# A change to a kernel

A Trainium2 kernel in Tile for eight cores. Each change is traced through the code before it is run; then its result is given, and at the end why.

## The inputs

From the reference program:

~~~python
D_MODEL = 1024
BATCH = 1
SEQ = 512
DEPTH = 1
CHUNK = 64
HEAD_DIM = 64
N_BRANCH = 4
BRANCH_WIDTH = D_MODEL // N_BRANCH
CONV_WIDTH = 3
SC_WIDTH = BRANCH_WIDTH
SB_HEADS = BRANCH_WIDTH // HEAD_DIM
SB_WIDTH = SB_HEADS * HEAD_DIM
SB_BLOCK = 128
RW_HEADS = BRANCH_WIDTH // HEAD_DIM
RW_WIDTH = RW_HEADS * HEAD_DIM
RW_DECAY_LORA = 64
RW_A_LORA = 64
RW_GATE_LORA = 128
RW_GN_EPS = 64e-5
RW_DECAY_SCALE = math.exp(-0.5)
SG_GROUPS = 4
SG_WIDTH = BRANCH_WIDTH
SG_GROUP_WIDTH = SG_WIDTH // SG_GROUPS
SG_CHUNK = 128
D_FF = ((8 * D_MODEL // 3 + 127) // 128) * 128
RMS_EPS = 1e-6
LN_EPS = 1e-5
SC_OFF = 0
SB_OFF = SC_OFF + 3 * SC_WIDTH
RW_OFF = SB_OFF + 3 * SB_WIDTH
RW_COLS = 3 * RW_WIDTH + RW_DECAY_LORA + RW_A_LORA + RW_GATE_LORA
SG_OFF = RW_OFF + RW_COLS
GATE_OFF = SG_OFF + 2 * SG_WIDTH
IN_COLS = GATE_OFF + N_BRANCH * D_MODEL
kernel_name = "hybrid_gated_parallel_streaming_encoder"
~~~

The reference program's inputs, by name, type and shape, before any split over the cores:

~~~text
x: bfloat16 [1, 512, 1024]
mix_norm_g: bfloat16 [1, 1024]
w_in: bfloat16 [1, 1024, 7168]
gate_b: bfloat16 [1, 4096]
sc_conv_w: bfloat16 [1, 3, 256]
sc_out: bfloat16 [1, 256, 1024]
sb_out: bfloat16 [1, 256, 1024]
rw_mu: bfloat16 [1, 1024]
rw_w0: bfloat16 [1, 256]
rw_w2: bfloat16 [1, 64, 256]
rw_a0: bfloat16 [1, 256]
rw_a2: bfloat16 [1, 64, 256]
rw_g2: bfloat16 [1, 128, 256]
rw_k_k: bfloat16 [1, 256]
rw_k_a: bfloat16 [1, 256]
rw_r_k: bfloat16 [1, 4, 64]
rw_gn_g: bfloat16 [1, 256]
rw_gn_b: bfloat16 [1, 256]
rw_out: bfloat16 [1, 256, 1024]
sg_ln_g: bfloat16 [1, 256]
sg_ln_b: bfloat16 [1, 256]
sg_w: bfloat16 [1, 4, 128, 128]
sg_b: bfloat16 [1, 4, 128]
sg_out: bfloat16 [1, 256, 1024]
w_o: bfloat16 [1, 1024, 1024]
ffn_norm_g: bfloat16 [1, 1024]
w_up: bfloat16 [1, 1024, 5632]
ffn_conv_w: bfloat16 [1, 3, 5632]
w_down: bfloat16 [1, 2816, 1024]
final_norm_g: bfloat16 [1024]
~~~

## The kernel

This version passes the check below. Parts that the changes do not touch are left out, as marked.

~~~python
from concourse import mybir
import concourse.bass as bass
import numpy as np
import ml_dtypes
AF = mybir.ActivationFunctionType
ALU = mybir.AluOpType
BF = mybir.dt.bfloat16
F32 = mybir.dt.float32
I32 = mybir.dt.int32
G8 = [list(range(8))]
def input_shard_spec():
    hd = ("core_a", "core_b")
    return {
        "rw_w0": (None, hd), "rw_a0": (None, hd), "rw_k_k": (None, hd), "rw_k_a": (None, hd),
        "rw_gn_g": (None, hd), "rw_gn_b": (None, hd), "rw_r_k": (None, hd, None),
        "sc_conv_w": (None, None, hd), "rw_w2": (None, None, hd), "rw_a2": (None, None, hd),
        "rw_g2": (None, None, hd), "sc_out": (None, None, hd), "sb_out": (None, None, hd),
        "rw_out": (None, None, hd), "sg_out": (None, None, hd),
    }
def _consts():
# ... lines 21 to 28 left out
    parts = {
        "ident": (p == c128),
        "tril": (c128 >= p),
# ... lines 32 to 39 left out
    for k, v in parts.items():
        off[k] = (o, v.shape[1])
        o += v.shape[1]
        cols.append(v.astype(np.float32))
# ... lines 44 to 53 left out
    for s in range(2):
        for qb in range(2):
            q = s * 256 + qb * 128 + np.arange(128)[:, None]
            mneg[s, :, qb, :] = np.where(kk < q, 0.0, -30000.0)
# ... lines 58 to 60 left out
def kernel(tc, ins, outs):
# ... lines 62 to 69 left out
    V, A, P, T, SP = nc.vector, nc.scalar, nc.gpsimd, nc.tensor, nc.sync
# ... lines 71 to 75 left out
    with tc.sbuf_pool(name="sb", bufs=1) as pool:
        MAIN = ("w_o", "w_u", "w_d", "evA", "evB", "evD", "evK", "evV", "evS", "evM", "mt", "gfn", "gfin", "xr",
                "pf", "wsc", "wsg", "wsb", "wrw", "hT", "cb", "cf", "cI", "nhalf", "dmy")
        XS = ("xt0", "xt1", "xh", "jk", "xn0", "xn1", "xnh")
        YS = ("aT", "ath", "akp", "acr", "aat", "gth", "mg0", "mg1", "mg2", "mg3", "mga1", "mga3")
        p1ctx = tc.sbuf_pool(name="ph1", bufs=1)
        cur = [p1ctx.__enter__()]
        xctx = tc.sbuf_pool(name="phx", bufs=1)
        poolX = xctx.__enter__()
        poolY = [None]
        late = [False]
        def tl(shape, dt, name, tag=None, bufs=1):
            if not late[0] and any(name.startswith(m) for m in MAIN):
                p_ = pool
            elif name in XS:
                p_ = poolX
            elif name in YS:
                p_ = poolY[0]
            else:
                p_ = cur[0]
            if tag is None:
                return p_.tile(shape, dt, name=name)
            return p_.tile(shape, dt, name=name, tag=tag, bufs=bufs)
        xt = [tl([128, 1024], BF, f"xt{i}") for i in range(2)]
        xh = tl([2, 1024], BF, "xh")
        p128 = tl([10, 128], BF, "p128")
        p64 = tl([7, 64], BF, "p64")
# ... lines 103 to 111 left out
        A.activation(dmy0[:], nhalf[:, 0:1], AF.Tanh)
        A.dma_start(out=p128[2:10, :], in_=ins["mix_norm_g"][0].rearrange("(r c) -> r c", c=128))
        A.dma_start(out=cI[:], in_=cb_t[:, 0:128])
        A.dma_start(out=p128[0:2, :], in_=ins["rw_mu"][0, 768:1024].rearrange("(r c) -> r c", c=128))
        for n_, r_ in (("rw_w0", 3), ("rw_a0", 4), ("rw_k_k", 5), ("rw_k_a", 6)):
            P.dma_start(out=p64[r_:r_ + 1, :], in_=ins[n_][:, :])
        for i in range(2):
            SP.dma_start(out=xt[i][:], in_=ins["x"][0, bass.ds(s * 256 + i * 128, 128), :])
        SP.dma_start(out=xh[:], in_=ins["x"][0, bass.ds(s * 254, 2), :])
        SP.dma_start(out=p64[0:3, :], in_=ins["rw_mu"][0, 0:768].rearrange("(g c) -> g c", g=3)[:, bass.ds(h * 64, 64)])
        def C(k):
            o, n = off[k]
            return cI[:] if k == "ident" else cb[:, o - 128:o - 128 + n]
        ident = cI[:]
        rst, pairm, i64f, idf = cf[:, 0:128], cf[:, 128:256], cf[:, 256:320], cf[:, 320:448]
        wv = ins["w_in"].rearrange("o (k p) c -> p (o k) c", p=128)
        w_wag = tl([128, 8, 256], BF, "w_wag")
        w_r = tl([128, 8, 3, 64], BF, "w_r")
        w_a = tl([128, 8, 3, 64], BF, "w_a")
        w_q = tl([128, 8, 3, 64], BF, "w_q")
        def ld64(dst, base, g):
            SP.dma_start(out=dst[:, :, g, :], in_=wv[:, :, bass.ds(base + g * 256 + h * 64, 64)])
        for q_ in range(2):
            SP.dma_start(out=w_wag[:, 4 * q_:4 * q_ + 4, :], in_=wv[:, 4 * q_:4 * q_ + 4, 2304:2560])
        SP.dma_start(out=flg[:], in_=flag_t[bass.ds(s, 1), :, :].rearrange("o p c -> (o p) c"))
        SP.dma_start(out=cf[:], in_=cf_t[:, :])
        ld64(w_r, 1536, 1)
        wl = tl([128, 64], BF, "wl")
        SP.dma_start(out=wl[0:64, :], in_=ins["rw_w2"][0, :, :])
        SP.dma_start(out=wl[64:128, :], in_=ins["rw_a2"][0, :, :])
        ld64(w_r, 1536, 0)
        ld64(w_r, 1536, 2)
        SP.dma_start(out=cb[:], in_=cb_t[:, 128:])
        wg2 = tl([128, 64], BF, "wg2")
        SP.dma_start(out=wg2[:], in_=ins["rw_g2"][0, :, :])
        SP.dma_start(out=p64b[0:1, :], in_=ins["rw_r_k"][0, :, :])
        SP.dma_start(out=p64b[1:2, :], in_=ins["rw_gn_g"][:, :])
        SP.dma_start(out=p64b[2:3, :], in_=ins["rw_gn_b"][:, :])
        SP.dma_start(out=p64b[3:6, :], in_=ins["sc_conv_w"][0, :, :])
        SP.dma_start(out=pgb[:], in_=ins["gate_b"][0].rearrange("(b r) -> b r", b=4)[:, bass.ds(h * 256, 256)])
        for g_ in (1, 0, 2):
# ... lines 153 to 158 stand in the diff
        w_su = tl([128, 8, 128], BF, "w_su")
        SP.dma_start(out=w_sv[:], in_=wv[:, :, 2816:3072])
        SP.dma_start(out=w_su[:], in_=wv[:, :, bass.ds(2560 + gp * 128, 128)])
        sgw = tl([128, 2, 128], BF, "sgw")
        SP.dma_start(out=sgw[:], in_=ins["sg_w"][0, bass.ds(gp * 2, 2), :, :].rearrange("g t s -> t g s"))
        sgg = tl([128, 128], BF, "sgg")
        sgb = tl([128, 128], BF, "sgb")
        SP.dma_start(out=sgg[:], in_=ins["sg_ln_g"][0, bass.ds(gp * 128, 128)].partition_broadcast(128))
        SP.dma_start(out=sgb[:], in_=ins["sg_ln_b"][0, bass.ds(gp * 128, 128)].partition_broadcast(128))
        sbs = tl([128, 128], BF, "sbs")
# ... lines 169 to 177 stand in the diff
                t_ = tl([128, 2, 256], BF, "w" + n_)
                SP.dma_start(out=t_[:], in_=ins[n_][0, :, :].rearrange("(g p) d -> p g d", p=128))
            else:
                t_ = tl([64, 4, 256], BF, "w" + n_)
                SP.dma_start(out=t_[:], in_=ins[n_][0, :, :].rearrange("(g p) d -> p g d", p=64))
# ... lines 183 to 187 left out
        for v_ in range(2):
            SP.dma_start(out=pf[:, v_, :], in_=ins["ffn_conv_w"][0][:, bass.ds(v_ * 2816 + pid * 352, 352)])
        SP.dma_start(out=pfn[:], in_=ins["ffn_norm_g"][0].rearrange("(r c) -> r c", c=128))
        for hf in range(2):
            SP.dma_start(out=xr[64 * hf:64 * hf + 64, :], in_=ins["x"][0, bass.ds(pid * 64, 64), hf * 512:hf * 512 + 512])
            SP.dma_start(out=gfin[64 * hf:64 * hf + 64, :], in_=ins["final_norm_g"][hf * 512:hf * 512 + 512].partition_broadcast(64))
        bulk = []
        def bulk_load(out_, in_):
            d = SP.dma_start(out=out_, in_=in_)
# ... lines 197 to 199 left out
            bulk.append(d)
# ... lines 201 to 206 left out
        for v_ in range(2):
            for q_ in range(4):
                bulk_load(w_u[:, 2 * q_:2 * q_ + 2, v_, :], wuv[:, 2 * q_:2 * q_ + 2, bass.ds(v_ * 2816 + pid * 352, 352)])
        w_d = []
        wdv = ins["w_down"][0].rearrange("(r q) d -> q r d", r=8)
        def load_wd(m_):
# ... lines 213 to 216 left out
            w_d.append(t_)
# ... lines 218 to 222 left out
        evA = tl([64, 8, 256], BF, "evA")
# ... lines 224 to 228 left out
        P.memset(mt[:], 0.0)
        psctx = tc.psum_pool(name="ps", bufs=1)
# ... lines 231 to 246 stand in the diff
        hka = tl([128, 2], F32, "hka")
        def small_params():
            V.tensor_scalar(out=om128[:], in0=q128[:, 0:2], scalar1=-1.0, scalar2=1.0, op0=ALU.mult, op1=ALU.add)
            V.tensor_scalar(out=om64[:], in0=q64[:, 0:3], scalar1=-1.0, scalar2=1.0, op0=ALU.mult, op1=ALU.add)
            V.tensor_scalar(out=hwa[:], in0=q64[:, 3:5], scalar1=0.5, scalar2=None, op0=ALU.mult)
            V.tensor_scalar(out=hka[:, 0:1], in0=q64[:, 6:7], scalar1=0.5, scalar2=None, op0=ALU.mult)
            V.tensor_scalar(out=hka[:, 1:2], in0=q64[:, 6:7], scalar1=-0.5, scalar2=1.0, op0=ALU.mult, op1=ALU.add)
        hgb = tl([128, 8], F32, "hgb")
        def late_params():
            prb = pst([128, 6], BF, "tp", 1)
            T.transpose(prb[0:64, :], p64b[:], ident[0:6, 0:6])
            T.transpose(prb[64:128, :], p64b[:], ident[0:6, 0:6])
            V.tensor_copy(q64[:, 7:13], prb[:])
            pgt = pst([128, 2, 4], BF, "tp", 1)
            for j_ in range(2):
                T.transpose(pgt[:, j_, :], pgb[:, j_ * 128:j_ * 128 + 128], ident[0:4, 0:4])
            V.tensor_scalar(out=hgb[:].rearrange("p (b j) -> p j b", j=2), in0=pgt[:], scalar1=0.5, scalar2=None, op0=ALU.mult)
# ... lines 264 to 268 left out
        hT = tl([128, 8, 258], BF, "hT")
        ss = [tl([128, 1], F32, f"ss{i}") for i in range(3)]
        rs = [tl([128, 1], F32, f"rs{i}") for i in range(3)]
# ... lines 272 to 274 left out
        V.scalar_tensor_tensor(out=junk()[:], in0=xt[0][:], scalar=1.0, in1=xt[0][:], op0=ALU.mult, op1=ALU.mult, accum_out=ss[0][:])
        A.activation(junk()[:], xt[1][:], AF.Square, accum_out=ss[1][:])
        A.activation(junk()[0:2, :], xh[:], AF.Square, accum_out=ss[2][0:2, :])
        pwm = pst([128, 512], F32, "pj", 2)
# ... lines 279 to 306 stand in the diff
        yctx = tc.sbuf_pool(name="phy", bufs=1)
        poolY[0] = yctx.__enter__()
        def proj128(w, col, c0, n, tag, bufs):
            ps = pst([128, n], F32, tag, bufs)
            for k in range(8):
                T.matmul(ps[:], lhsT=w[:, k, col:col + 128], rhs=hT[:, k, c0:c0 + n], start=(k == 0), stop=(k == 7))
            return ps
        def projPC(w, g, c0, n, tag, bufs):
            ps = pst([128, n], F32, tag, bufs)
            for k in range(8):
                for j in range(2):
                    T.matmul(ps[64 * j:64 * j + 64, :], lhsT=w[:, k, g, :], rhs=hT[:, k, c0 + 128 * j:c0 + 128 * j + n],
                             start=(k == 0), stop=(k == 7))
            return ps
# ... lines 321 to 329 stand in the diff
            return t1
        def lerp_b(ps, t1, n, mu, dt, name):
            z = tl([128, n], dt, name)
            V.scalar_tensor_tensor(out=z[:], in0=ps[:, 0:n], scalar=mu, in1=t1[:], op0=ALU.mult, op1=ALU.add)
            return z
# ... lines 335 to 339 left out
                    fn(i, slice(64 * j, 64 * j + 64))
# ... lines 341 to 357 stand in the diff
            cb2 = tl([128, 128], F32, "cb2")
            V.scalar_tensor_tensor(out=cb2[:], in0=cx[:, 1:129], scalar=q64[:, 11:12], in1=ca[:], op0=ALU.mult, op1=ALU.add)
            yield
            cc3 = tl([128, 128], F32, "cc3")
            V.scalar_tensor_tensor(out=cc3[:], in0=cx[:, 0:128], scalar=q64[:, 10:11], in1=cb2[:], op0=ALU.mult, op1=ALU.add)
            yield
            ya_ = tl([64, 256], BF, "ya_")
            for j in range(2):
                J = slice(64 * j, 64 * j + 64)
                V.tensor_tensor(out=ya_[:, 128 * j:128 * j + 128], in0=ps_b[J, 2:130], in1=cc3[J, :], op=ALU.mult)
            yield
            cc.remote_dma_broadcast_einops(evA[:], ya_[:], remote_sem=semA, repeat="R p f -> S p R f")
            cc.wait_inc(semA, 16, acquire=[evA[:]])
            yield
        def branch_d():
            GC = float(np.sqrt(2 / np.pi))
            hd = tl([128, 8, 128], BF, "hd")
# ... lines 375 to 402 stand in the diff
            tu = tl([128, 128], F32, "gut")
            A.activation(tu[:], au[:], AF.Tanh, scale=GC)
# ... lines 405 to 410 left out
            rv = tl([128, 1], F32, "rv")
            rsq_pool(rv[:], ba_[:, 1:2], 4e-5, 1)
            gu = tl([128, 128], F32, "gug")
            V.scalar_tensor_tensor(out=gu[:], in0=tu[:], scalar=1.0, in1=zu[:], op0=ALU.add, op1=ALU.mult)
            pw_ = pst([128, 2, 128], BF, "tp", 1)
            for g_ in range(2):
                T.transpose(pw_[:, g_, :], sgw[:, g_, :], ident)
            yield
            wT = tl([128, 2, 128], BF, "wT")
            V.tensor_tensor(out=wT[:], in0=pw_[:], in1=C("tril").unsqueeze(1).to_broadcast([128, 2, 128]), op=ALU.mult)
            yield
            vn = tl([128, 128], F32, "vn")
            V.tensor_scalar(out=vn[:], in0=gv[:, bass.ds(gp * 128, 128)], scalar1=ba_[:, 0:1], scalar2=rv[:], op0=ALU.subtract, op1=ALU.mult)
            yield
            vn2 = tl([128, 128], F32, "vn2")
            P.tensor_tensor(out=vn2[:], in0=vn[:], in1=sgg[:], op=ALU.mult)
            vl = tl([128, 128], BF, "vl")
            P.tensor_tensor(out=vl[:], in0=vn2[:], in1=sgb[:], op=ALU.add)
            yield
            pmx = pst([128, 128], F32, "tp", 1)
            for g_ in range(2):
                T.matmul(pmx[64 * g_:64 * g_ + 64, :], lhsT=vl[:, 64 * g_:64 * g_ + 64], rhs=wT[:, g_, :], start=True, stop=True)
            yield
            mx = tl([128, 128], F32, "mx")
            V.tensor_tensor(out=mx[:], in0=pmx[:], in1=sbs[:], op=ALU.add)
# ... lines 436 to 438 left out
            cc.remote_dma_broadcast_einops(evD[:], yd[:], remote_sem=semD, repeat="R p f -> S p R f")
# ... lines 440 to 452 stand in the diff
            yield
# ... lines 454 to 456 left out
            pgb = pst([128, 2, 128], F32, "pj", 2)
            for j in range(2):
                T.matmul(pgb[64 * j:64 * j + 64, 0, :], lhsT=wg2[:], rhs=sg[:, 128 * j:128 * j + 128], start=True, stop=True)
            T.matmul(pgb[:, 1, :], lhsT=C("bones"), rhs=rkr[:], start=True, stop=True)
            yield
            gs = tl([128, 128], F32, "gs")
# ... lines 463 to 469 stand in the diff
            yield
        def branch_t():
            vsel = tl([128, 4, 64], BF, "vsel")
            aT = tl([128, 4, 256], BF, "aT")
            th, cR, at = {}, {}, {}
            def scores(qb):
                psc = pst([128, 512], F32, "at", 1)
                T.matmul(psc[:], lhsT=ident, rhs=mneg[:, qb * 512:qb * 512 + 512], start=True, stop=False)
                T.matmul(psc[:], lhsT=st_["qT"][:, 128 * qb:128 * qb + 128], rhs=evK[:, bass.ds(2 * h, 2), :], start=False, stop=True)
                return psc
            def keep(qb, psc):
                th[qb] = tl([128, 512], F32, "ath", "ath", 2)
                A.activation(th[qb][:], psc[:], AF.Tanh, scale=0.5)
            def kp(qb):
# ... lines 484 to 491 stand in the diff
                    P.tensor_tensor(out=at[qb][:, hf * 256:hf * 256 + 256], in0=cR[qb][:, 1 + hf * 256:257 + hf * 256], in1=cR[qb][:, hf * 256:hf * 256 + 256], op=ALU.subtract)
            def trn(qb):
                pat = pst([128, 4, 128], BF, "tp", 1)
                for kb in range(4):
                    T.transpose(pat[:, kb, :], at[qb][:, kb * 128:kb * 128 + 128], ident)
                return pat
# ... lines 498 to 514 stand in the diff
            A.copy(aT[:, :, 0:128], pa0[:])
            diff(1)
            P.tensor_copy(vsel[:].rearrange("p (a b) c -> p a (b c)", a=2), evV[:, bass.ds(2 * h, 2), :])
# ... lines 518 to 522 left out
            pyb = pst([64, 256], F32, "at", 1)
# ... lines 524 to 533 left out
        def branch_G():
            prev = None
# ... lines 536 to 545 stand in the diff
            prev()
            yield
        def zmm(b_, nm, ev, tags):
            pz_ = []
            evr = ev[:].rearrange("p (h s) f -> p h s f", s=2)
            for dt in range(2):
                pzz = pst([128, 256], F32, *tags)
                if nm == "sg_out":
                    for c_ in range(2):
                        for g_ in range(2):
                            T.matmul(pzz[:, 128 * c_:128 * c_ + 128], lhsT=wo_[nm][:, g_, dt * 128:dt * 128 + 128],
                                     rhs=evr[:, 2 * g_ + c_, bass.ds(s, 1), :], start=(g_ == 0), stop=(g_ == 1))
                else:
                    for g_ in range(4):
                        T.matmul(pzz[:], lhsT=wo_[nm][:, g_, dt * 128:dt * 128 + 128],
                                 rhs=evr[:, g_, bass.ds(s, 1), :], start=(g_ == 0), stop=(g_ == 3))
                pz_.append(pzz)
            return pz_
        def zmul(b_, pz_):
            t_ = tl([128, 2, 256], F32, f"mg{b_}", "ath", 2)
            for dt in range(2):
                V.scalar_tensor_tensor(out=t_[:, dt, :], in0=gth[:, b_, dt, :], scalar=1.0, in1=pz_[dt][:], op0=ALU.add, op1=ALU.mult)
            return t_
        def zadd(b_, x_, y_):
            n_ = tl([128, 2, 256], F32, f"mga{b_}", "acr", 2)
# ... lines 571 to 573 left out
        gens = {"a": branch_a(), "d": branch_d(), "g": branch_g(), "t": branch_t(), "G": branch_G()}
        def fill(spec):
            for c_ in spec:
                if c_ != " ":
                    next(gens[c_])
        ps_wa = proj128(w_wag, 0, 1, 257, "pj", 2)
        t1wa = lerp_a(ps_wa, 256, om128[:, 0:1], "zwa")
        zwa = lerp_b(ps_wa, t1wa, 256, q128[:, 0:1], BF, "zwa")
        fill("d")
        ps_k = projPC(w_r, 1, 1, 129, "pj", 2)
        tw = tl([64, 256], BF, "tw")
# ... lines 585 to 593 stand in the diff
            T.matmul(pslw[64 * j:64 * j + 64, :], lhsT=wl[0:64, :], rhs=tw[:, 128 * j:128 * j + 128], start=True, stop=True)
# ... lines 595 to 597 left out
        A.activation(kq[:], zk[:], AF.Square, scale=q64[:, 5:6])
        kx = tl([128, 128], F32, "kx")
        V.tensor_scalar(out=kx[:], in0=zk[:], scalar1=q64[:, 5:6], scalar2=None, op0=ALU.mult)
        thw = tl([128, 128], F32, "thw")
        tha = tl([128, 128], F32, "tha")
        A.activation(thw[:], pslw[:], AF.Tanh, scale=0.5, bias=hwa[:, 0:1])
# ... lines 604 to 610 stand in the diff
        rk = tl([128, 2], F32, "rk")
        P.tensor_tensor(out=rk[:], in0=xs[:], in1=nhalf[:, 0:2], op=ALU.pow)
        lw = tl([128, 128], F32, "lw")
        V.tensor_scalar(out=lw[:], in0=thw[:], scalar1=-CW, scalar2=-CW, op0=ALU.mult, op1=ALU.add)
        L = tl([128, 2, 64], F32, "L")
        V.tensor_tensor_scan(out=L[:].rearrange("p a b -> p (a b)"), data0=rst, data1=lw[:], initial=0.0, op0=ALU.mult, op1=ALU.add)
# ... lines 617 to 619 left out
        V.tensor_scalar(out=nag[:], in0=tha[:], scalar1=-0.5, scalar2=-0.5, op0=ALU.mult, op1=ALU.add)
        kms = tl([128, 128], F32, "kms")
        A.activation(kms[:], tha[:], AF.Identity, scale=hka[:, 0:1], bias=hka[:, 1:2])
        km = tl([128, 128], F32, "km")
        P.tensor_tensor(out=km[:], in0=zk[:], in1=kms[:], op=ALU.mult)
        t1r = lerp_a(ps_r, 128, om64[:, 0:1], "zr")
        A.activation(E1[:, :, 1:65], L[:], AF.Exp)
        En = tl([128, 2, 64], F32, "En")
        A.activation(En[:], L[:], AF.Exp, scale=-1.0)
        zr = lerp_b(ps_r, t1r, 128, q64[:, 0:1], F32, "zr")
# ... lines 630 to 636 stand in the diff
        V.tensor_tensor(out=kn[:], in0=kx[:], in1=pkn[:], op=ALU.mult)
        ar = tl([128, 2, 2, 64], BF, "ar")
        V.tensor_tensor(out=ar[:, :, 0, :], in0=v2(kn), in1=E1[:, :, 0:64], op=ALU.mult)
        bn = tl([128, 128], F32, "bn")
        V.tensor_tensor(out=bn[:], in0=kn[:], in1=nag[:], op=ALU.mult)
        bt = tl([128, 2, 64], BF, "bt")
        V.tensor_tensor(out=bt[:], in0=v2(bn), in1=En[:], op=ALU.mult)
        V.tensor_tensor(out=ar[:, :, 1, :], in0=v2(zr), in1=E1[:, :, 1:65], op=ALU.mult)
        qT = tl([64, 256], BF, "qT")
        kTs = tl([64, 256], BF, "kTs")
        A.copy(kTs[:], ps_qk[64:128, :])
        A.mul(qT[:], ps_qk[0:64, :], 0.125)
        Ec = tl([128, 2, 64], F32, "Ec")
        for i in range(2):
            A.activation(Ec[:, i, :], L[:, i, :], AF.Exp, scale=-1.0, bias=L[:, i, 63:64])
        st_["qT"], st_["zr"], st_["km"] = qT, zr, km
        ps_va = pst([128, 2, 64], F32, "at", 1)
# ... lines 654 to 660 stand in the diff
        q4(lambda i, J: T.matmul(pA[J, i, 0:2, :], lhsT=bt[J, i, :], rhs=ar[J, i, :, :], start=True, stop=True))
# ... lines 662 to 664 left out
        for i in range(2):
            P.tensor_copy(PT[:, i, 1, :], C("i64"))
# ... lines 667 to 671 left out
        vs = tl([128, 128], BF, "vs")
# ... lines 673 to 678 stand in the diff
        zv = lerp_b(ps_v, t1v, 128, q64[:, 2:3], BF, "zv")
        st_["zv"] = zv
        V.tensor_tensor(out=RX[:, :, 2, :], in0=pX[:], in1=bc2(C("xof")), op=ALU.mult)
        V.tensor_tensor(out=AM[:, 0, :, :], in0=pA[:, 0, 1:4, :],
                        in1=C("m4")[:, 64:256].rearrange("p (a b) -> p a b", a=3), op=ALU.mult)
# ... lines 684 to 686 left out
        i64 = C("i64")
# ... lines 688 to 692 left out
        for st in range(4):
            last = st == 3
            pa = pst([128, 2, 2, 64], F32, "rw", 2)
# ... lines 696 to 701 left out
            PT2 = tl([128, 2, 2, 64], BF, f"PT{st + 1}", "PTt_", 2)
            if not last:
                Pn2 = tl([128, 2, 64], BF, f"Pn{st + 1}", "Pnt_", 2)
# ... lines 705 to 707 left out
            PT, Pn = PT2, Pn2
# ... lines 709 to 732 stand in the diff
        q4(lambda i, J: T.matmul(pRN[i][J, :, :], lhsT=PT[J, i, 1, :], rhs=RX[J, i, :, :], start=True, stop=True))
        NT = tl([128, 2, 64], BF, "NT")
        V.tensor_copy(NT[:], pNT[:])
# ... lines 736 to 742 stand in the diff
        q4(lambda i, J: T.matmul(pR1[J, i, :, :], lhsT=NT[J, i, :], rhs=RN[J, i, 0:2, :], start=True, stop=True))
        N2 = tl([128, 2, 64], BF, "N2")
# ... lines 745 to 756 stand in the diff
        PTt = tl([128, 2, 64], BF, "PTt")
# ... lines 758 to 764 stand in the diff
        pQ = [pst([128, 128], F32, tg_, nb_) for tg_, nb_ in (("rw", 2), ("rw", 2), ("rw2", 1), ("rwA", 1))]
# ... lines 766 to 781 left out
                V.tensor_copy(SP_[Jc[c + 1], c + 1, :], pQ[c][Jc[c + 1], :])
# ... lines 783 to 793 stand in the diff
        cc.remote_dma_broadcast_einops(evS[:], sE[:], remote_sem=semS, repeat="R p f -> S p R f")
        cc.wait_inc(semS, 16, acquire=[evS[:]])
        pH = pst([128, 2, 64], F32, "rw", 2)
# ... lines 797 to 803 left out
        for c in range(4):
            j, i = cji[c]
            J = Jc[c]
            T.matmul(pY[i][J, :], lhsT=AM[J, i, 0, :], rhs=WU[J, i, 1, :], start=True, stop=False)
# ... lines 808 to 817 stand in the diff
            j, i = cji[c]
# ... lines 819 to 823 left out
        for i in range(2):
# ... lines 825 to 837 stand in the diff
        V.scalar_tensor_tensor(out=y1[:], in0=pyt[:].rearrange("p a b -> p (a b)"), scalar=q64[:, 8:9], in1=st_["bob"][:], op0=ALU.mult, op1=ALU.add)
        yc = tl([64, 256], BF, "yc")
# ... lines 840 to 849 stand in the diff
        fill("G G G")
# ... lines 851 to 856 stand in the diff
            V.scalar_tensor_tensor(out=t_[:, dt, :], in0=gth[:, 2, dt, :], scalar=1.0, in1=pz_[dt][:], op0=ALU.add, op1=ALU.mult)
            V.tensor_tensor(out=mt[:, bass.ds(4 * s, 4), dt, :], in0=acc[:, dt, :].rearrange("p (q t) -> p q t", q=4),
                            in1=t_[:, dt, :].rearrange("p (q t) -> p q t", q=4), op=ALU.add)
        msctx.__exit__(None, None, None)
# ... lines 861 to 866 left out
        V.tensor_copy(ms[:], evM[:].rearrange("p (h s) f -> p h s f", s=2)[:, :, bass.ds(sq, 1), :].rearrange("p h o f -> p h (o f)"))
        psctx.__exit__(None, None, None)
        psctx = tc.psum_pool(name="ps2", bufs=1)
        pp2 = psctx.__enter__()
        pu = [pp2.tile([128 if m % 3 < 2 else 96, 512], F32, name=f"pu{m}") for m in range(6)]
        pX1 = pp2.tile([128, 512], F32, name="pX1")
        for kc in range(8):
            for hf in range(2):
                T.matmul(pX1[64 * hf:64 * hf + 64, :], lhsT=ms[:, kc // 2, (kc % 2) * 64:(kc % 2) * 64 + 64],
                         rhs=w_o[:, kc, hf * 512:hf * 512 + 512], start=(kc == 0), stop=(kc == 7))
# ... lines 877 to 880 left out
        cur[0] = lctx.__enter__()
# ... lines 882 to 886 left out
        for m in range(6):
            w_ = 128 if m % 3 < 2 else 96
            T.transpose(pfp[0:w_, 4 * m:4 * m + 3], pf[:, m // 3, (m % 3) * 128:(m % 3) * 128 + w_], ident[0:3, 0:3])
        T.transpose(pfp[:, 24:32], pfn[:], ident[0:8, 0:8])
# ... lines 891 to 895 left out
        V.tensor_scalar(out=gf[:], in0=pfp[:, 24:32], scalar1=32.0, scalar2=None, op0=ALU.mult)
# ... lines 897 to 914 left out
        V.scalar_tensor_tensor(out=x1[:], in0=pX1[:], scalar=0.5, in1=xr[:], op0=ALU.mult, op1=ALU.add)
        V.scalar_tensor_tensor(out=jn[:], in0=x1[:], scalar=1.0, in1=x1[:], op0=ALU.mult, op1=ALU.mult, accum_out=sn[:])
# ... lines 917 to 921 left out
        V.tensor_scalar(out=h2[:], in0=x1b[:], scalar1=rn[:], scalar2=None, op0=ALU.mult)
        ph2 = pp2.tile([128, 4, 128], BF, name="ph2", tag="pmisc")
        for j in range(4):
            T.transpose(ph2[:, j, :], h2[:, j * 128:j * 128 + 128], ident)
        h2m = [tl([128, 128], BF, f"h2m{j}") for j in range(4)]
        gfv = gf[:].rearrange("p (f j) -> p j f", f=2)
        for j in range(4):
            if j % 2 == 0:
                V.tensor_tensor(out=h2m[j][:].rearrange("p (f t) -> p f t", f=2), in0=ph2[:, j, :].rearrange("p (f t) -> p f t", f=2),
                                in1=gfv[:, j, :].unsqueeze(2).to_broadcast([128, 2, 64]), op=ALU.mult)
            else:
                for hf in range(2):
                    A.activation(h2m[j][:, hf * 64:hf * 64 + 64], ph2[:, j, hf * 64:hf * 64 + 64], AF.Copy, scale=gf[:, hf * 4 + j:hf * 4 + j + 1])
# ... lines 935 to 939 left out
        def upmm(m, k_):
            j, hf = k_ // 2, k_ % 2
            w_ = 128 if m % 3 < 2 else 96
            c0 = (m % 3) * 128
            T.matmul(pu[m][:], lhsT=w_u[:, hf * 4 + j, m // 3, c0:c0 + w_],
                     rhs=evH[j][:, :, hf * 64:hf * 64 + 64], start=(k_ == 0), stop=(k_ == 7))
        acts = []
        for q in range(3):
# ... lines 948 to 952 left out
            for m in (q, q + 3):
                u_ = tl([w_, 512], F32, f"up{m}")
                A.activation(u_[:], pu[m][:], AF.Copy, scale=fc[0:w_, 4 * m + 2:4 * m + 3])
                V.scalar_tensor_tensor(out=u_[:, 1:512], in0=pu[m][:, 0:511], scalar=fc[0:w_, 4 * m + 1:4 * m + 2], in1=u_[:, 1:512], op0=ALU.mult, op1=ALU.add)
                V.scalar_tensor_tensor(out=u_[:, 2:512], in0=pu[m][:, 0:510], scalar=fc[0:w_, 4 * m:4 * m + 1], in1=u_[:, 2:512], op0=ALU.mult, op1=ALU.add)
                us.append(u_)
# ... lines 959 to 962 left out
            acts.append(a_)
# ... lines 964 to 970 left out
        for m in range(3):
            for r in range(8):
                for hf in range(2):
                    T.matmul(pD[64 * hf:64 * hf + 64, :], lhsT=evF[m][:, r, :], rhs=w_d[m][:, r, hf * 512:hf * 512 + 512], start=(n == 0), stop=(n == 23))
                n += 1
        x2 = tl([128, 512], F32, "x2")
        V.tensor_tensor(out=x2[:], in0=pD[:], in1=x1[:], op=ALU.add)
# ... lines 978 to 980 left out
        V.tensor_tensor(out=xg[:], in0=x2[:], in1=gl[:], op=ALU.mult)
        rf = rowscale(sf, "n3")
        ob = tl([128, 512], BF, "ob")
        V.tensor_scalar(out=ob[:, 0:320], in0=xg[:, 0:320], scalar1=rf[:], scalar2=None, op0=ALU.mult)
        A.activation(ob[:, 320:512], xg[:, 320:512], AF.Copy, scale=rf[:])
# ... lines 986 to 990 left out
        for hf in range(2):
            (SP if hf == 0 else A).dma_start(out=ov[:, :, hf * 512:hf * 512 + 512], in_=evO[64 * hf:64 * hf + 64, :, :])
        psctx.__exit__(None, None, None)
        lctx.__exit__(None, None, None)
~~~

## The check

Each version is built for the chip and then run in the instruction-level simulator with its race detector on. The run must end, and the outputs must be finite and agree with the reference within bounds. A version can fail by a data race, a semaphore race, a deadlock, NaN or inf, wrong values, a read of memory that it has not written, or a refusal by the build. The simulator fills memory that was never written with NaN and refuses most reads of bytes that still belong to an earlier tile. Tile gives a tile its slot at its first write; tiles of one tag take their slots in the order in which the code first writes them, while other ready work may be reordered; a deadlock over slots is found when the kernel is built.

## Change 1, to the kernel above

~~~diff
--- before.py
+++ after.py
@@ -153,6 +153,10 @@
             ld64(w_q, 768, g_)
         for g_ in (0, 1, 2):
             ld64(w_a, 0, g_)
+        w_g = tl([128, 8, 4, 256], BF, "w_g")
+        def ld_g(b_):
+            SP.dma_start(out=w_g[:, :, b_, :], in_=wv[:, :, bass.ds(3072 + b_ * 1024 + h * 256, 256)])
+        ld_g(0)
         mneg = tl([128, 1024], BF, "mneg")
         SP.dma_start(out=mneg[:], in_=mneg_t[bass.ds(s, 1), :, :].rearrange("o p c -> (o p) c"))
         w_sv = tl([128, 8, 256], BF, "w_sv")
@@ -169,9 +173,9 @@
         for g_ in range(2):
             SP.dma_start(out=sbs[64 * g_:64 * g_ + 64, :],
                          in_=ins["sg_b"][0, bass.ds(gp * 2 + g_, 1), :].rearrange("o t -> (o t)").partition_broadcast(64))
-        w_g = tl([128, 8, 4, 256], BF, "w_g")
-        for b_ in (0, 3, 1, 2):
-            SP.dma_start(out=w_g[:, :, b_, :], in_=wv[:, :, bass.ds(3072 + b_ * 1024 + h * 256, 256)])
+        ld_g(3)
+        ld_g(1)
+        ld_g(2)
         wo_ = {}
         for n_ in ("sc_out", "sg_out", "sb_out", "rw_out"):
             if n_ == "sg_out":
@@ -231,16 +235,13 @@
         pp = psctx.__enter__()
         def pst(shape, dt, tag, bufs):
             return pp.tile(shape, dt, tag=tag, bufs=bufs, name=tag)
+        ET = mybir.EngineType
+        msctx = tc.manual_schedule(engines={ET.PE, ET.DVE, ET.Activation, ET.Pool})
+        msctx.__enter__()
         pr = pst([128, 20], BF, "tp", 1)
-        T.transpose(pr[:, 0:10], p128[:], ident[0:10, 0:10])
-        T.transpose(pr[0:64, 10:17], p64[:], ident[0:7, 0:7])
-        T.transpose(pr[64:128, 10:17], p64[:], ident[0:7, 0:7])
         q128 = tl([128, 10], F32, "q128")
         q64 = tl([128, 13], F32, "q64")
         g32 = tl([128, 8], F32, "g32")
-        V.tensor_scalar(out=g32[:], in0=pr[:, 2:10], scalar1=32.0, scalar2=None, op0=ALU.mult)
-        V.tensor_copy(q128[:, 0:2], pr[:, 0:2])
-        V.tensor_copy(q64[:, 0:7], pr[:, 10:17])
         om64 = tl([128, 3], F32, "om64")
         om128 = tl([128, 2], F32, "om128")
         hwa = tl([128, 2], F32, "hwa")
@@ -279,28 +280,40 @@
         def warm(n, w, src):
             for _ in range(n):
                 T.matmul(pwm[:, 0:src.shape[-1]], lhsT=w, rhs=src, start=True, stop=True)
-        warm(5, xt[0][:, 0:128], xt[0][:, 0:512])
+        warm(4, xt[0][:, 0:128], xt[0][:, 0:512])
+        T.transpose(pr[:, 0:10], p128[:], ident[0:10, 0:10])
+        T.transpose(pr[0:64, 10:17], p64[:], ident[0:7, 0:7])
+        T.transpose(pr[64:128, 10:17], p64[:], ident[0:7, 0:7])
+        warm(6, xt[1][:, 0:128], xt[1][:, 0:512])
+        xn = [tl([128, 1024], BF, f"xn{i}") for i in range(2)]
+        xnh = tl([2, 1024], BF, "xnh")
         for i in range(2):
             rsq_pool(rs[i][:], ss[i][:], EPS1, 1)
         rsq_pool(rs[2][0:2, :], ss[2][0:2, :], EPS1, 1)
         P.tensor_scalar(out=rs[2][0:2, :], in0=rs[2][0:2, :], scalar1=flg[0:2, :], scalar2=None, op0=ALU.mult)
-        xn = [tl([128, 1024], BF, f"xn{i}") for i in range(2)]
-        xnh = tl([2, 1024], BF, "xnh")
         V.tensor_scalar(out=xn[0][:], in0=xt[0][:], scalar1=rs[0][:], scalar2=None, op0=ALU.mult)
+        V.tensor_scalar(out=g32[:], in0=pr[:, 2:10], scalar1=32.0, scalar2=None, op0=ALU.mult)
+        V.tensor_copy(q128[:, 0:2], pr[:, 0:2])
+        V.tensor_copy(q64[:, 0:7], pr[:, 10:17])
         V.tensor_scalar(out=xn[1][:], in0=xt[1][:], scalar1=rs[1][:], scalar2=None, op0=ALU.mult)
-        V.tensor_scalar(out=xnh[:], in0=xh[:], scalar1=rs[2][0:2, :], scalar2=None, op0=ALU.mult)
         ph = pst([128, 8, 2], BF, "tp", 1)
+        pts = []
         for i in range(2):
             pt = pst([128, 8, 128], BF, "rw", 2)
             for k in range(8):
                 T.transpose(pt[:, k, :], xn[i][:, k * 128:k * 128 + 128], ident)
+            pts.append(pt)
+        for i in range(2):
+            pt = pts[i]
             c0 = 2 + 128 * i
             for k in range(3):
                 A.activation(hT[:, k, c0:c0 + 128], pt[:, k, :], AF.Copy, scale=g32[:, k:k + 1])
             V.tensor_tensor(out=hT[:, 3:8, c0:c0 + 128], in0=pt[:, 3:8, :],
                             in1=g32[:, 3:8].unsqueeze(2).to_broadcast([128, 5, 128]), op=ALU.mult)
-        for k in range(8):
-            T.transpose(ph[:, k, :], xnh[:, k * 128:k * 128 + 128], ident[0:2, 0:2])
+            if i == 0:
+                V.tensor_scalar(out=xnh[:], in0=xh[:], scalar1=rs[2][0:2, :], scalar2=None, op0=ALU.mult)
+                for k in range(8):
+                    T.transpose(ph[:, k, :], xnh[:, k * 128:k * 128 + 128], ident[0:2, 0:2])
         V.tensor_tensor(out=hT[:, :, 0:2], in0=ph[:], in1=g32[:].unsqueeze(2).to_broadcast([128, 8, 2]), op=ALU.mult)
         small_params()
         xctx.__exit__(None, None, None)
@@ -321,9 +334,6 @@
         cctx = tc.collective(replica_groups=G8, shared_outs=[evK[:], evV[:], evS[:], evA[:], evB[:], evC[:], evD[:]], sems=6)
         cc = cctx.__enter__()
         semKV, semS, semA, semD, semB, semC = cc.sems
-        ET = mybir.EngineType
-        msctx = tc.manual_schedule(engines={ET.PE, ET.DVE, ET.Activation, ET.Pool})
-        msctx.__enter__()
         def lerp_a(ps, n, om, name):
             t1 = tl([128, n], F32, name + "t", "lt%d" % n, 2)
             A.activation(t1[:], ps[:, 1:n + 1], AF.Copy, scale=om)
@@ -341,17 +351,33 @@
         def bc2(ap, n=64):
             return ap.unsqueeze(1).to_broadcast([128, 2, n])
         st_ = {}
+        def proj_half(ps, w, g, c0, n, hf):
+            for k in range(4 * hf, 4 * hf + 4):
+                for j in range(2):
+                    T.matmul(ps[64 * j:64 * j + 64, :], lhsT=w[:, k, g, :], rhs=hT[:, k, c0 + 128 * j:c0 + 128 * j + n],
+                             start=(k == 0), stop=(k == 7))
+        def mm8(ps, lf, rf, hf):
+            for k in range(4 * hf, 4 * hf + 4):
+                T.matmul(ps[:], lhsT=lf(k), rhs=rf(k), start=(k == 0), stop=(k == 7))
         def branch_a():
-            ps_c = projPC(w_a, 1, 0, 130, "pj", 2)
+            ps_c = pst([128, 130], F32, "pj", 2)
+            proj_half(ps_c, w_a, 1, 0, 130, 0)
+            yield
+            proj_half(ps_c, w_a, 1, 0, 130, 1)
             yield
             cs = tl([128, 130], F32, "cs")
             A.copy(cs[:], ps_c[:])
-            ps_x = projPC(w_a, 2, 0, 130, "pj", 2)
+            ps_x = pst([128, 130], F32, "pj", 2)
+            proj_half(ps_x, w_a, 2, 0, 130, 0)
+            yield
+            proj_half(ps_x, w_a, 2, 0, 130, 1)
             yield
             cx = tl([128, 130], F32, "cx")
             V.tensor_tensor(out=cx[:], in0=ps_x[:], in1=cs[:], op=ALU.mult)
-            ps_b = projPC(w_a, 0, 0, 130, "pj", 2)
-            yield
+            ps_b = pst([128, 130], F32, "tp", 1)
+            proj_half(ps_b, w_a, 0, 0, 130, 0)
+            yield
+            proj_half(ps_b, w_a, 0, 0, 130, 1)
             ca = tl([128, 128], F32, "ca")
             P.tensor_scalar(out=ca[:], in0=cx[:, 2:130], scalar1=q64[:, 12:13], scalar2=None, op0=ALU.mult)
             yield
@@ -375,28 +401,29 @@
             P.tensor_copy(hd[:], hT[:, :, bass.ds(2 + hh * 128, 128)])
             yield
             ps_sv = pst([128, 256], F32, "pj", 2)
-            for k in range(8):
-                T.matmul(ps_sv[:], lhsT=hd[:, k, :], rhs=w_sv[:, k, :], start=(k == 0), stop=(k == 7))
-            yield
+            for hf in range(2):
+                mm8(ps_sv, lambda k: hd[:, k, :], lambda k: w_sv[:, k, :], hf)
+                yield
             zv_ = tl([128, 256], F32, "gvz")
             av = tl([128, 256], F32, "gva")
             A.copy(zv_[:], ps_sv[:])
             A.activation(av[:], ps_sv[:], AF.Square)
+            yield
             ps_su = pst([128, 128], F32, "pj", 2)
-            for k in range(8):
-                T.matmul(ps_su[:], lhsT=w_su[:, k, :], rhs=hd[:, k, :], start=(k == 0), stop=(k == 7))
-            yield
+            for hf in range(2):
+                mm8(ps_su, lambda k: w_su[:, k, :], lambda k: hd[:, k, :], hf)
             P.tensor_scalar(out=av[:], in0=av[:], scalar1=0.044715, scalar2=1.0, op0=ALU.mult, op1=ALU.add)
             P.tensor_tensor(out=av[:], in0=av[:], in1=zv_[:], op=ALU.mult)
+            yield
             zu = tl([128, 128], F32, "guz")
             au = tl([128, 128], F32, "gua")
             A.copy(zu[:], ps_su[:])
             A.activation(au[:], ps_su[:], AF.Square)
             yield
+            tv = tl([128, 256], F32, "gvt")
+            A.activation(tv[:], av[:], AF.Tanh, scale=GC)
             P.tensor_scalar(out=au[:], in0=au[:], scalar1=0.044715, scalar2=1.0, op0=ALU.mult, op1=ALU.add)
             P.tensor_tensor(out=au[:], in0=au[:], in1=zu[:], op=ALU.mult)
-            tv = tl([128, 256], F32, "gvt")
-            A.activation(tv[:], av[:], AF.Tanh, scale=GC)
             yield
             gv = tl([128, 256], F32, "gvg")
             V.scalar_tensor_tensor(out=gv[:], in0=tv[:], scalar=1.0, in1=zv_[:], op0=ALU.add, op1=ALU.mult)
@@ -440,13 +467,15 @@
             cc.wait_inc(semD, 16, acquire=[evD[:]])
             yield
         def branch_g():
+            ps_g = pst([128, 257], F32, "pj", 2)
+            for hf in range(2):
+                mm8(ps_g, lambda k: w_wag[:, k, 128:256], lambda k: hT[:, k, 1:258], hf)
+                yield
+            zgt = lerp_a(ps_g, 256, om128[:, 1:2], "zg")
+            yield
+            zg = lerp_b(ps_g, zgt, 256, q128[:, 1:2], F32, "zg")
             rkr = tl([128, 128], BF, "rkr")
             V.scalar_tensor_tensor(out=rkr[:], in0=st_["zr"][:], scalar=q64[:, 7:8], in1=st_["km"][:], op0=ALU.mult, op1=ALU.mult)
-            ps_g = proj128(w_wag, 128, 1, 257, "pj", 2)
-            yield
-            zgt = lerp_a(ps_g, 256, om128[:, 1:2], "zg")
-            yield
-            zg = lerp_b(ps_g, zgt, 256, q128[:, 1:2], F32, "zg")
             yield
             tg = tl([128, 256], F32, "tg")
             A.activation(tg[:], zg[:], AF.Tanh, scale=0.5)
@@ -463,7 +492,6 @@
             A.copy(gs[:], pgb[:, 0, :])
             bo = tl([128, 128], F32, "bo")
             V.tensor_tensor(out=bo[:], in0=pgb[:, 1, :], in1=st_["zv"][:], op=ALU.mult)
-            yield
             bob = tl([128, 128], F32, "bob")
             P.tensor_scalar(out=bob[:], in0=bo[:], scalar1=q64[:, 9:10], scalar2=None, op0=ALU.add)
             st_["gs"], st_["bob"] = gs, bob
@@ -484,8 +512,10 @@
                 P.tensor_scalar(out=th[qb][:], in0=th[qb][:], scalar1=-0.5, scalar2=0.5, op0=ALU.mult, op1=ALU.add)
                 cR[qb] = tl([128, 513], F32, "acr", "acr", 2)
                 P.memset(cR[qb][:, 512:513], 1.0)
-            def scan(qb):
-                V.tensor_tensor_scan(out=cR[qb][:, 0:512][:, ::-1], data0=th[qb][:, ::-1], data1=th[qb][:, ::-1], initial=1.0, op0=ALU.mult, op1=ALU.bypass)
+            def scan(qb, hf):
+                o = 256 - 256 * hf
+                V.tensor_tensor_scan(out=cR[qb][:, o:o + 256][:, ::-1], data0=th[qb][:, o:o + 256][:, ::-1], data1=th[qb][:, o:o + 256][:, ::-1],
+                                     initial=(1.0 if hf == 0 else cR[qb][:, 256:257]), op0=ALU.mult, op1=ALU.bypass)
             def diff(qb):
                 at[qb] = tl([128, 512], BF, "aat", "aat", 2)
                 for hf in range(2):
@@ -498,17 +528,22 @@
             p0 = scores(0)
             yield
             keep(0, p0)
+            yield
+            kp(0)
+            yield
             p1 = scores(1)
             yield
-            kp(0)
             keep(1, p1)
             yield
+            scan(0, 0)
             kp(1)
             yield
-            scan(0)
-            yield
-            scan(1)
+            scan(0, 1)
+            yield
+            scan(1, 0)
             diff(0)
+            yield
+            scan(1, 1)
             yield
             pa0 = trn(0)
             yield
@@ -536,10 +571,12 @@
             for b_ in (0, 3, 1, 2):
                 for dt in range(2):
                     pg = pst([128, 256], F32, "pj", 2)
-                    for k in range(8):
-                        T.matmul(pg[:], lhsT=w_g[:, k, b_, dt * 128:dt * 128 + 128], rhs=hT[:, k, 2:258], start=(k == 0), stop=(k == 7))
-                    if prev is not None:
-                        prev()
+                    for hf in range(2):
+                        mm8(pg, lambda k: w_g[:, k, b_, dt * 128:dt * 128 + 128], lambda k: hT[:, k, 2:258], hf)
+                        if hf == 0 and prev is not None:
+                            prev()
+                        if hf == 0:
+                            yield
                     def prev(pg=pg, b_=b_, dt=dt):
                         A.activation(gth[:, b_, dt, :], pg[:], AF.Tanh, scale=0.5, bias=hgb[:, 2 * b_ + dt:2 * b_ + dt + 1])
                     yield
@@ -585,9 +622,8 @@
         A.activation(tw[:], zwa[0:64, :], AF.Tanh)
         t1k = lerp_a(ps_k, 128, om64[:, 1:2], "zk")
         zk = lerp_b(ps_k, t1k, 128, q64[:, 1:2], F32, "zk")
-        ps_qk = pst([128, 256], F32, "at", 1)
-        for k in range(8):
-            T.matmul(ps_qk[:], lhsT=w_q[:, k, 0:2, :], rhs=hT[:, k, 2:258], start=(k == 0), stop=(k == 7))
+        ps_r = projPC(w_r, 0, 1, 129, "pj", 2)
+        ps_v = projPC(w_r, 2, 1, 129, "tp", 1)
         pslw = pst([128, 128], F32, "rw", 2)
         psla = pst([128, 128], F32, "rw", 2)
         for j in range(2):
@@ -604,7 +640,9 @@
         pss = pst([128, 2], F32, "rw2", 1)
         T.matmul(pss[:], lhsT=kq[:], rhs=C("bones")[:, 0:65:64], start=True, stop=True)
         A.activation(tha[:], psla[:], AF.Tanh, scale=0.5, bias=hwa[:, 1:2])
-        ps_r = projPC(w_r, 0, 1, 129, "pj", 2)
+        ps_qk = pst([128, 256], F32, "at", 1)
+        for k in range(8):
+            T.matmul(ps_qk[:], lhsT=w_q[:, k, 0:2, :], rhs=hT[:, k, 2:258], start=(k == 0), stop=(k == 7))
         CW = 0.5 * float(np.exp(-0.5))
         xs = tl([128, 2], F32, "xs")
         V.tensor_scalar(out=xs[:], in0=pss[:], scalar1=1e-24, scalar2=None, op0=ALU.max)
@@ -630,7 +668,6 @@
         pkn = pst([128, 128], F32, "rw", 2)
         for j in range(2):
             T.matmul(pkn[64 * j:64 * j + 64, :], lhsT=rk[:, j:j + 1].to_broadcast([128, 64]), rhs=idf, start=True, stop=True)
-        ps_v = projPC(w_r, 2, 1, 129, "pj", 2)
         kt = tl([128, 2, 64], BF, "kt")
         P.tensor_tensor(out=kt[:], in0=v2(km), in1=En[:], op=ALU.mult)
         kn = tl([128, 128], F32, "kn")
@@ -654,7 +691,7 @@
         for b_ in range(2):
             for k in range(8):
                 T.matmul(ps_va[:, b_, :], lhsT=hT[:, k, 2 + 128 * b_:130 + 128 * b_], rhs=w_q[:, k, 2, :], start=(k == 0), stop=(k == 7))
-        late_params()
+        fill("a a")
         pX = pst([128, 2, 64], F32, "rw", 2)
         q4(lambda i, J: T.matmul(pX[J, i, :], lhsT=ar[J, i, 0, :], rhs=bt[J, i, :], start=True, stop=True))
         pA = pst([128, 2, 4, 64], F32, "rwA", 1)
@@ -673,6 +710,7 @@
         A.copy(vs[:], ps_va[:].rearrange("p a b -> p (a b)"))
         t1v = lerp_a(ps_v, 128, om64[:, 2:3], "zv")
         RX = tl([128, 2, 3, 64], BF, "RX")
+        fill("a a")
         AM = tl([128, 2, 3, 64], BF, "AM")
         V.tensor_tensor(out=PT[:, :, 0, :], in0=pA[:, :, 0, :], in1=bc2(C("xt16")), op=ALU.mult)
         V.tensor_tensor(out=Pn[:], in0=pX[:], in1=bc2(C("x16")), op=ALU.mult)
@@ -709,24 +747,23 @@
             if st == 0:
                 V.tensor_tensor(out=AM[:, 1, :, :], in0=pA[:, 1, 1:4, :],
                                 in1=C("m4")[:, 64:256].rearrange("p (a b) -> p a b", a=3), op=ALU.mult)
+                late_params()
+            elif st == 1:
                 pT = pst([128, 2, 4, 64], F32, "rwA", 1)
                 q4(lambda i, J: T.matmul(pT[J, i, 0, :], lhsT=ar[J, i, 0, :], rhs=i64[J, :], start=True, stop=True))
                 q4(lambda i, J: T.matmul(pT[J, i, 1, :], lhsT=bh[J, i, :], rhs=i64[J, :], start=True, stop=True))
                 q4(lambda i, J: T.matmul(pT[J, i, 2, :], lhsT=kh[J, i, :], rhs=i64[J, :], start=True, stop=True))
                 q4(lambda i, J: T.matmul(pT[J, i, 3, :], lhsT=zv2[J, i, :], rhs=i64[J, :], start=True, stop=True))
-                fill("a")
-            elif st == 1:
                 A.copy(tm[:, 0, :, :], pT[:, 0, 1:4, :])
                 A.copy(tm[:, 1, :, :], pT[:, 1, 1:4, :])
                 A.copy(RX[:, :, 0, :], pT[:, :, 0, :])
-                fill("a")
             elif st == 2:
+                fill("a t")
+            else:
                 pAV = pst([128, 2, 64], F32, "rwA", 1)
                 q4(lambda i, J: T.matmul(pAV[J, i, :], lhsT=AM[J, i, 1, :], rhs=tm[J, i, 2, :], start=True, stop=True))
                 A.copy(RX[:, :, 1, :], pAV[:])
-                fill("a")
-            else:
-                fill("d a")
+                fill("a t")
         pRN = [pst([128, 3, 64], F32, "rw", 2), pst([128, 3, 64], F32, "rw", 2)]
         pNT = pst([128, 2, 64], F32, "rw2", 1)
         q4(lambda i, J: T.matmul(pNT[J, i, :], lhsT=RX[J, i, 2, :], rhs=PT[J, i, 1, :], start=True, stop=True))
@@ -736,7 +773,7 @@
         RN = tl([128, 2, 3, 64], BF, "RN")
         A.copy(RN[:, 0, :, :], pRN[0][:])
         V.tensor_copy(RN[:, 1, :, :], pRN[1][:])
-        fill("d a")
+        fill("t a a t")
         pN2 = pst([128, 2, 64], F32, "rw2", 1)
         q4(lambda i, J: T.matmul(pN2[J, i, :], lhsT=RN[J, i, 2, :], rhs=NT[J, i, :], start=True, stop=True))
         pR1 = pst([128, 2, 2, 64], F32, "rw", 2)
@@ -745,12 +782,12 @@
         A.copy(N2[:], pN2[:])
         R1 = tl([128, 2, 2, 64], BF, "R1")
         V.tensor_tensor(out=R1[:], in0=pR1[:], in1=RN[:, :, 0:2, :], op=ALU.add)
-        fill("d a g")
+        fill("a G G t")
         pWU = pst([128, 2, 2, 64], F32, "rw", 2)
         q4(lambda i, J: T.matmul(pWU[J, i, :, :], lhsT=N2[J, i, :], rhs=R1[J, i, :, :], start=True, stop=True))
         WU = tl([128, 2, 2, 64], BF, "WU")
         V.tensor_tensor(out=WU[:], in0=pWU[:], in1=R1[:], op=ALU.add)
-        fill("d g a")
+        fill("t a d d")
         pPF = pst([128, 2, 2, 64], F32, "rw", 2)
         q4(lambda i, J: T.matmul(pPF[J, i, 0, :], lhsT=WU[J, i, 0, :], rhs=tm[J, i, 0, :], start=True, stop=True))
         q4(lambda i, J: T.matmul(pPF[J, i, 1, :], lhsT=WU[J, i, 0, :], rhs=AM[J, i, 0, :], start=True, stop=True))
@@ -758,7 +795,7 @@
         V.tensor_tensor(out=PTt[:], in0=pPF[:, :, 0, :], in1=dg[:], op=ALU.add)
         FT = tl([128, 2, 64], BF, "FT")
         V.tensor_tensor(out=FT[:], in0=pPF[:, :, 1, :], in1=ar[:, :, 1, :], op=ALU.add)
-        fill("d a t g")
+        fill("d d t")
         J0, J1 = slice(0, 64), slice(64, 128)
         Jc = (J0, J0, J1, J1)
         cji = ((0, 0), (0, 1), (1, 0), (1, 1))
@@ -783,11 +820,11 @@
         for c in range(4):
             chainQ(c)
         chainP(0)
-        fill("d g t")
+        fill("g t d")
         chainP(1)
-        fill("d g")
+        fill("g d")
         chainP(2)
-        fill("d g t")
+        fill("G t d g")
         chainP(3)
         sE = tl([128, 64], BF, "sE")
         V.tensor_copy(sE[:], pQ[3][:, 0:64])
@@ -808,10 +845,9 @@
             T.matmul(pY[i][J, :], lhsT=AM[J, i, 2, :], rhs=tm[J, i, 2, :], start=False, stop=False)
             if c > 0:
                 T.matmul(pY[i][J, :], lhsT=FT[J, i, :], rhs=SP_[J, c, 0:64], start=False, stop=False)
-        fill("t")
-        fill("d d g")
-        fill("G d t")
-        fill("G t g")
+        fill("g G t d")
+        fill("G g d G d")
+        fill("G t g t d")
         Sin = tl([128, 64], BF, "Sin")
         V.tensor_scalar(out=Sin[:], in0=evS[:, bass.ds(2 * h, 1), :].rearrange("p a b -> p (a b)"), scalar1=flg[:], scalar2=None, op0=ALU.mult)
         for c in range(4):
@@ -825,13 +861,11 @@
             V.bn_aggr(out=ba2[:, i, :], in_=bs2[:, i, :])
         rg = tl([128, 2], F32, "rg")
         rsq_pool(rg[:], ba2[:, :, 1], 64e-5, 2)
-        fill("G t d")
-        pz0 = zmm(0, "sc_out", evA, ("rw", 2))
-        z0 = zmul(0, pz0)
+        fill("G d t G d g")
         yn = tl([128, 2, 64], BF, "yn")
         for i in range(2):
             V.tensor_scalar(out=yn[:, i, :], in0=pY[i][:], scalar1=ba2[:, i, 0:1], scalar2=rg[:, i:i + 1], op0=ALU.subtract, op1=ALU.mult)
-        fill("G d t t t")
+        fill("G t d t G g")
         pyt = pst([128, 2, 64], F32, "rw2", 1)
         q4(lambda i, J: T.matmul(pyt[J, i, :], lhsT=yn[J, i, :], rhs=i64[J, :], start=True, stop=True))
         y1 = tl([128, 128], F32, "y1")
@@ -840,10 +874,11 @@
         for j in range(2):
             J = slice(64 * j, 64 * j + 64)
             V.tensor_tensor(out=yc[:, 128 * j:128 * j + 128], in0=y1[J, :], in1=st_["gs"][J, :], op=ALU.mult)
-        fill("t t")
         cc.remote_dma_broadcast_einops(evC[:], yc[:], remote_sem=semC, repeat="R p f -> S p R f")
         cc.wait_inc(semC, 16, acquire=[evC[:]])
-        fill("t G G")
+        fill("G t d")
+        pz0 = zmm(0, "sc_out", evA, ("rw", 2))
+        z0 = zmul(0, pz0)
         pz3 = zmm(3, "sg_out", evD, ("rw", 2))
         z3 = zmul(3, pz3)
         acc = zadd(3, z0, z3)
@@ -851,6 +886,7 @@
         pz1 = zmm(1, "sb_out", evB, ("rw", 2))
         z1 = zmul(1, pz1)
         acc = zadd(1, acc, z1)
+        fill("G G")
         pz_ = zmm(2, "rw_out", evC, ("rw", 2))
         t_ = tl([128, 2, 256], F32, "mg2", "ath", 2)
         for dt in range(2):
~~~

### Trace

1. Hunks in order.
   - `w_g` and `ld_g(0)` move up the SP queue; `ld_g(3)`, `ld_g(1)` and `ld_g(2)` stay at the old place.
   - `msctx` (`manual_schedule` for PE, DVE, Activation and Pool) opens before `pr`. The `pr` transposes and reads move later, and `warm` becomes 4 + 6.
   - Both `pt` (tag "rw", 2) are written before either is read; `xnh`/`ph` move inside i == 0.
   - branch_a: the three projections become halves with yields, and `ps_b` moves from "pj" to "tp" (1).
   - branch_d: halves, with other yields. branch_g: `ps_g` comes first, in halves, and one yield goes.
   - branch_t: scans in 256-column halves, with more yields. branch_G: a yield after each half.
   - Main line: `ps_r`/`ps_v` earlier, `ps_v` from "pj" to "tp"; `ps_qk`, `late_params`, `pT` and `pAV` later; most `fill` strings new; `pz0`/`z0` later.

2. Start-up. Is `pr` ("tp", 1) read before `ph` takes its slot? The reads into `g32`, `q128` and `q64` stand before `xn[1]`, and `ph` is first written inside i == 0, later in code. `xn[1]` waits on DVE for the three `pr` transposes, which PE issues before any `pt`. Both `pt` fit in two "rw" slots. `hT` at i == 0 needs `pt` 0 and `g32`, both earlier. This closes.

3. `w_g`: each `ld_g` writes one b_ slice, and all four calls stand before branch_G's first step. `ld_g(0)` precedes everything that reads `w_g[:, :, 0, :]`. Closed.

4. Operands of the split scan. `initial=cR[qb][:, 256:257]` is a [128,1] fp32 SBUF operand. The reversed hf = 0 scan covers columns 511 down to 256, so column 256 is written by scan(qb, 0) before scan(qb, 1). `diff(0)` in step t8 reads columns 0..512 of `cR[0]`: both halves (t6, t7) plus the memset of column 512 in `kp(0)` (t3). `diff(1)` in t11 follows t9. Closed.

5. Generator counts.
   - a has 10 steps (h0, h1, cs + h0, h1, cx + ps_b h0, h1 + ca, cb2, cc3, ya_, send). The fills give 2+2+1+1+2+1+1 = 10.
   - G has 2·8 + 1 = 17 steps; the fills give 2+1+1+2+1+2+2+1+3+2 = 17.
   - g drew 8 before. The change adds one step and removes one, and the new fills give 8; `st_["bob"]` comes in g8, before `y1`.
   - t drew 13 before, with `trn(0)` in step 7. Now `trn(0)` is step 10, so 16 are needed and 16 are drawn.
   - d drew 14 before; two steps are added, and 16 are drawn.
   - `gth[:, 0]` is complete in G5, `gth[:, 3]` in G9, `gth[:, 1]` in G13 and `gth[:, 2]` in G17, each before its `zmul` or final product. No StopIteration and no early read.

6. "pj" (2 slots, taken from a free pool). G1 opens pg(0,0), d2 opens `ps_sv`, d4 reads `ps_sv`, and d5 opens `ps_su` in the freed slot. g1 then wants `ps_g` while pg(0,0) and `ps_su` are both held. Can PE stall there for ever? `ps_su` is read by ACT in d6 of the same `fill("g t d")`, and between g1 and d6 only t8 stands, which is DVE and Pool work. ACT reaches d6, so the slot frees. G3 writes pg(0,1) while pg(0,0) and `ps_g` are held. The ACT read `prev()` needs only pg(0,0), whose eight matmuls are earlier on PE, so that frees too. Later trips: G7, G9 and G13 find a free slot, and G11 waits only for `prev()` on pg(1,0), finished in G10. "pj" closes.

7. "tp" (1 slot), first part. `ps_v` is written after `ph` and read by `t1v` and `zv` before the st loop, so before `prb` at st == 0. `pgt` follows `prb` in DVE order. `ps_b` is opened at st == 2 (a5) and last read in a9, inside `fill("a G G t")`. The next "tp" user comes much later. Closed.

8. "tp", second part: where do branch_t's `pat` and branch_d's `pw_` fall?
   - t draws before the trio after `pY`: 1, 1, 2, 1, 1, 1, 1, 1 = 9. Hence t10, `pa0 = trn(0)`, is in `fill("g G t d")`. `A.copy(aT[:, :, 0:128], pa0[:])` is the first line of t11, in `fill("G t g t d")`.
   - d draws: 1, 2, 2, 1, 1, 1 = 8, then d9 in `fill("g G t d")`, and d10 and d11 in `fill("G g d G d")`.
   - The step holding `pw_`: in the new code d7 is `tv`, and d8 starts with `gv` and `tu`. Lines 405 to 410 are left out. The old 14 draws need three yields in lines 405 to 410 and 436 to 438 together. Those lines must also make `ba_` with its statistics, and `yd`, which leaves at most two and one. So two yields stand before `rv`, and `pw_` is in d10. Were there one fewer, `pw_` would be d9, right after t10.

9. Does the single "tp" slot pass from `pa0` to `pw_`? Code order from t10:
   - PE: `trn(0)`; G5 = pg(3,0) first half; d10 = `T.transpose(pw_[:, g_, :], ...)`; G6 = pg(3,0) second half; G7 = pg(3,1) first half.
   - ACT: G5 `prev()` on pg(0,1); g5 `tg`; G7 `prev()` on pg(3,0); t11 `A.copy(..., pa0[:])`.

   `pw_` needs the slot of `pa0`, which is released only after t11's copy. On ACT that copy stands behind the `prev()` of G7, `A.activation(gth[:, b_, dt, :], pg[:], ...)` with b_ = 3, dt = 0. This activation reads pg(3,0), whose k = 4..7 matmuls are G6's and stand on PE behind the `pw_` transposes.

10. Can the circle open? PE and ACT are both in the `manual_schedule` set, so they keep code order. The Trainium skill's PSUM page says matmuls start and complete in program order and that the ScalarE queue is strict FIFO. TensorE's reorder window only pulls LDWEIGHTS ahead, so G6's matmuls do not pass the stalled transposes. Tag "tp" has one buffer, and all eight banks are already in use: pj 2, rw 2, at 1, tp 1, rw2 1, rwA 1. `pa0` has no reader other than t11's copy. The circle PE `pw_` → ACT copy of `pa0` → ACT `prev()` on pg(3,0) → PE G6 → PE `pw_` does not open. With `pw_` in d9 the same circle stands, since G5 and G6 are both behind it.

11. The old fills for comparison. `pw_` was step 8 and `wT` step 9, both before `trn(0)` in `fill("G t d")`. There `trn(0)` waited only for `pmx`, which `mx` reads on DVE in the d right after it, with no PE work between. The new interleaving and the split G step create the circle.

12. Remaining places. "rwA": `pA` is last read at st == 0, `pT` is used at st == 1 and `pAV` at st == 3, in order. "at": p0 (t1, t2), then p1 (t4, t5), with `ps_qk` and `ps_va` read earlier. The "rw" pair for `pz0` comes after the last reads of `pQ[1]` and `pH`. These close.

13. Weighing. Counts, data and operands hold. One fault stands and does not depend on timing: the "tp" slot cycle across PE and ACT, met after `pY` in `fill("G g d G d")` and `fill("G t g t d")`. A slot deadlock is found when the kernel is built, so the forecast is that the build reports a deadlock. The residual doubt lies in the left-out lines 405 to 410 and in how strictly the manual schedule keeps ACT's order.

Verdict before the run: it deadlocks (chance of passing: 8 in 100).

### Result

The version deadlocked.

~~~text
concourse.bass_interp.DeadlockException: Deadlock detected!
Tile tp_927 (needed by I-928, InstMatmult from kernel.py::444) is waiting for a slot of tag 'tp' (without tag= or offset=, a tile's tag is its name) of pool 'ps' (bufs=1); all of that tag's slots are held by tp_904.
If the tiles on a line above must be live at the same time, raise bufs= for their tag or give some of them another tag.
Core 0, ins I-929, InstMatmult from kernel.py::444 deadlocked waiting for instruction I-928, InstMatmult from kernel.py::444 to start in instruction I-929
Core 0, ins I-930, InstMatmult from kernel.py::361 deadlocked waiting for instruction I-929, InstMatmult from kernel.py::444 to start in instruction I-930
Core 0, ins I-931, InstMatmult from kernel.py::361 deadlocked waiting for instruction I-930, InstMatmult from kernel.py::361 to start in instruction I-931
Core 0, ins I-932, InstMatmult from kernel.py::361 deadlocked waiting for instruction I-931, InstMatmult from kernel.py::361 to start in instruction I-932
Core 0, ins I-935, InstTensorTensor from kernel.py::447 deadlocked waiting for instruction I-929, InstMatmult from kernel.py::444 to complete in instruction I-935
Core 0, ins I-935, InstTensorTensor from kernel.py::447 deadlocked waiting for instruction I-928, InstMatmult from kernel.py::444 to complete in instruction I-935
Core 0, ins I-939, InstMatmult from kernel.py::361 deadlocked waiting for instruction I-938, InstMatmult from concourse/ke
~~~

## Trying a fix

Steps 9 and 10 found it: tp_927 is `pw_`, needed by I-928 of line 444, and the holder tp_904 is `pa0`. I-930 to I-932 of line 361 are G6's matmuls, so `pw_` is d10. The message is cut after I-939. Drawing t11 before d10 breaks the circle.

~~~diff
--- before.py
+++ after.py
@@ -847,6 +847,6 @@
                 T.matmul(pY[i][J, :], lhsT=FT[J, i, :], rhs=SP_[J, c, 0:64], start=False, stop=False)
         fill("g G t d")
-        fill("G g d G d")
-        fill("G t g t d")
+        fill("G t g d G d")
+        fill("G g t d")
         Sin = tl([128, 64], BF, "Sin")
         V.tensor_scalar(out=Sin[:], in0=evS[:, bass.ds(2 * h, 1), :].rearrange("p a b -> p (a b)"), scalar1=flg[:], scalar2=None, op0=ALU.mult)
~~~

ACT now copies `pa0` right after G5's `prev()` on pg(0,1), whose matmuls precede `pw_` on PE. The totals stay 16 for t, 16 for d, 17 for G and 8 for g. The second `trn` likely stays in t12, after `wT` in d11, and its copy in t13, before `pmx` in d14. Left-out lines 518 to 522 and faults later in the run are the remaining risk. Chance of passing: 83 in 100.

The patched version passed the check.

The pass confirms that drawing t11 before d10 opens the circle, and that no later slot fault was hidden behind it. The patch cures the fault and keeps every part of the change, with the same draws per generator. It was not run on a chip. It gives up t11's place after G7. Another place to mend is `pw_` itself, which reads only `sgw` and `ident` and could be drawn well before `trn(0)`. The places t12 and t13 were a guess at left-out lines.

## Why change 1 failed

The rule is the one in the message: a tile waits while all slots of its tag are held. It closes a circle here because PE and ACT keep code order under `manual_schedule`. Before the change, `pw_` and `wT` were drawn before `trn(0)`, so `pw_` never waited for the slot of `pa0`. The circle comes from the new order of the draws. Whole G steps in that same order would close it too, since the `prev()` of G7 would read a tile whose matmuls, all in G6, stand behind `pw_` on PE.

On a chip. The build stops while the instructions are being ordered, so no program exists and nothing reaches a chip.

The trace in hindsight. The forecast was right. Steps 8 to 10 decided it.

Step 8 placed `pw_` by inferring two yields in left-out lines. The ids support d10: tiles and instructions share one numbering (tp_927, I-928), so four G6 matmuls and the tile `wT` fit 930 to 934, before I-935. With d9, G5 would come next, and the tile of its `pg` would take 930, which the message gives to a matmul.

Step 6 says that G11 waits for "`prev()` on pg(1,0), finished in G10". If "finished" is read of `prev()`, it is too early: G10 finishes only the matmuls, and that `prev()` is called in G11. The conclusion holds either way.

Step 11 gives the split G step as part of what creates the circle. The split decides only which G matmuls stand behind `pw_`; the interleaving alone is enough.

Step 5's place for `bob` (g8) also rests on a yield in left-out lines. The failing build settles step 13's doubt about ACT's order, and the patched version, which moves only a `t` draw, agrees.

To carry over. When interleaved generators under a manual schedule are re-spaced, list for each tag the first write and last read of its tiles in the new order. Where a tile's first write stands in code before the last read that would free its slot, check that no work queued behind that write on its engine is needed, directly or through other engines, before that read can run.
